# A change to a kernel

A Trainium2 kernel in raw Bass. Each change is traced through the code before it is run; then its result is given, and at the end why.

## The inputs

From the reference program:

~~~python
D_MODEL = 1024
BATCH = 1
SEQ = 256
DEPTH = 1
HEAD_DIM = 64
MIX_WIDTH = D_MODEL
RWKV_WIDTH = MIX_WIDTH // 2
MOBA_WIDTH = MIX_WIDTH - RWKV_WIDTH
RWKV_HEADS = RWKV_WIDTH // HEAD_DIM
MOBA_HEADS = MOBA_WIDTH // HEAD_DIM
DECAY_LORA = max(32, int(round(1.8 * D_MODEL ** 0.5 / 32)) * 32)
AAA_LORA = max(32, int(round(1.8 * D_MODEL ** 0.5 / 32)) * 32)
GATE_LORA = max(32, int(round(0.6 * D_MODEL ** 0.8 / 32)) * 32)
RWKV_LN_EPS = 64e-5
RWKV_PROJ = 3 * RWKV_WIDTH + DECAY_LORA + AAA_LORA + GATE_LORA
MOBA_PROJ = 3 * MOBA_WIDTH
IN_COLS = RWKV_PROJ + MOBA_PROJ
MOBA_BLOCK = 256
MOBA_TOPK = 3
MOBA_QUERY_CHUNK = 16
N_EXPERTS = 32
TOP_K = 4
D_FF = D_MODEL
SWIGLU_LIMIT = 7.0
SWIGLU_ALPHA = 1.702
EXPERT_ROWS = 128
NORM_EPS = 1e-6
N_MIXERS = 2
N_MEM = 256
MEM_HEADS = 4
MEM_HD = 64
SB_HEADS = 12
SB_HD = 64
SB_BLOCK = 128
HG_HEADS = 6
HG_DK = 128
HG_DV = 128
HG_CHUNK = 64
D_FF_2 = 4 * D_MODEL
D_MIX = SB_HEADS * SB_HD + MEM_HEADS * MEM_HD
LN_EPS = 1e-5
def setup_inputs(seed=0):
    out = dict(first_inputs(seed))
    for name, value in second_inputs(seed + 1).items():
        if name != "x":
            out[name + "_2"] = value
    return out
def setup_inputs(seed=0):
    import zlib
    import numpy as np
    out = dict(_drawn_inputs(seed))
    spreads = {}
    factors = {'norm1_g': 3.438,
     'rwkv_w_up': 8.0,
     'rwkv_k_k': 25.269,
     'rwkv_k_a': 3.539,
     'rwkv_ln_g': 18.589,
     'rwkv_ln_b': 45.591,
     'q_norm_g': 8.0,
     'k_norm_g': 8.0,
     'b_router': 30.878,
     'b_gate_up': 62.231,
     'b_down': 64.0,
     'ln_ffn_b_2': 2.782,
     'norm2_g': 4.894}
    for name, (base, spread) in spreads.items():
        noise = np.random.default_rng([zlib.crc32(name.encode()), seed]).standard_normal(out[name].shape)
        drawn = base * np.exp(spread * noise) if base else spread * noise
        out[name] = __import__('jax').numpy.asarray(drawn.astype(out[name].dtype))
    for name, factor in factors.items():
        out[name] = (out[name] * factor).astype(out[name].dtype)
    return out
~~~

## The kernel

This version passes the check below. Parts that the changes do not touch are left out, as marked.

~~~python
from contextlib import ExitStack
import math
import numpy as np
import concourse.bass as bass
from concourse import mybir
F32 = mybir.dt.float32
I32 = mybir.dt.int32
ALU = mybir.AluOpType
ACT = mybir.ActivationFunctionType
AX = mybir.AxisListType
P = 128
D = 1024
T = 256
KT = D // P
TT = T // P
HD = 64
RW = 512
RT = RW // P
LOW, GLOW = 64, 160
LORA = 2 * LOW + GLOW
E_N = 32
FF = 1024
SB_W = 768
FF2 = 4096
BIG = -1.0e30
EXP_HALF = math.exp(-0.5)
ATT_SCALE = HD ** -0.5
ALPHA = 2.0 ** 0.25
# ... lines 29 to 35 stand in the diff
CHUNKS_E = 6
N_MOE = E_N * CHUNKS_E
TOP_K = 4
N_ITEM = E_N + (T * TOP_K - 1) // CAP + 1
N_PRO = 22
LEVELS = [1, 2, 4, 8, 16, 32, 64]
ROW = {}
_r = 0
for _name, _n in [("b_ada", 48), ("c", 8), ("norm1_g", 8), ("norm2_g", 8), ("mu", 15), ("w0", 4), ("a0", 4),
                  ("k_k", 4), ("k_a", 4), ("r_k", 4), ("ln_g", 4), ("ln_b", 4), ("qn", 1), ("kn", 1)]:
    ROW[_name] = _r
    _r += _n
N_ROWS = _r
ROW2 = {"lnm_g": N_ROWS, "lnm_b": N_ROWS + 8, "lnf_g": N_ROWS + 16, "lnf_b": N_ROWS + 24}
N_ROWS2 = 32
N_FIRST = ROW["norm2_g"]
MILESTONES = {
    "tensor": [
        "par_turned", "xss", "mod_turned", "par2_turned", "lora_w", "lora_a", "lora_g", "kkss", "bonss", "qkss", "vturned",
        "biki_turned", "shift_0", "shift_1", "wsh_spread", "logits", "ranks",
    ],
    "scalar": [
        "sigc_ready", "h_ready", "tanh_ready", "gate_sig", "sg_ready", "a_ready", "kksq",
        "g_copied", "kk_norm", "decays", "fac_ready", "qk_rs", "vtok_ready", "biki_tok",
        "shift_out", "prob_e", "p1_copied",
    ],
    "vector": [
        "eps_ready", "xsq_d", "silc_ready", "mods_ready", "kk_raw", "q_ready", "fac_arg",
        "kk_ready", "rk_ready", "biki_ready", "qk_inv", "bonus_ready", "cen_ready", "y_ready",
        "shift_ready", "wsh_ready", "zeroed", "lbias_out", "neg_max", "sel_mask", "wt_ready", "npass_ready",
        "up_s0", "x_sums", "up_s1", "hid_s0", "up_s2", "hid_s1", "up_s3", "hid_s2", "up_s4", "hid_s3", "up_s5", "hid_s4",
        "up_s6", "hid_s5", "down_t0", "hid_s6", "down_t1", "hid_s7",
        "down_t2", "down_t3", "down_t4", "down_t5", "down_t6", "down_t7",
    ],
}
class Chain:
    def __init__(self, eng, sem):
        self.eng, self.sem, self.n = eng, sem, 0
    def add(self, ins):
        self.n += 1
        ins.then_inc(self.sem, 1)
    def wait(self):
        self.eng.wait_ge(self.sem, self.n)
    def link(self, ins):
        self.add(ins)
        self.wait()
def build(nc, a, out):
    ctx = ExitStack()
    with ctx:
        def sb(name, shape, dt=F32):
            return ctx.enter_context(nc.sbuf_tensor(name, shape, dt))
        sems = {}
        def S(name):
            if name not in sems:
                sems[name] = ctx.enter_context(nc.semaphore(name))
            return sems[name]
        passed = {e: 0 for e in MILESTONES}
        def mark(name):
            e = next(e for e in MILESTONES if name in MILESTONES[e])
            assert MILESTONES[e][passed[e]] == name, (e, name)
            passed[e] += 1
            return S(f"{e}_milestones"), 1
        def at(name):
            e = next(e for e in MILESTONES if name in MILESTONES[e])
            return S(f"{e}_milestones"), MILESTONES[e].index(name) + 1
        ring = sb("ring", [P, RING, SLOT])
        ident = sb("ident", [P, P])
        ones = sb("ones", [P, P])
        pos_tri = sb("pos_tri", [P, P])
        iota = sb("iota", [P, T])
        neg_tri = sb("neg_tri", [P, P])
        neg_ones = sb("neg_ones", [P, P])
        km = sb("km", [P, 2, T])
        vmem = sb("vmem", [P, 2, T])
        sb_neg = sb("sb_neg", [P, 3 * P])
        strip = sb("strip", [P, 62])
        par = sb("par", [P, N_ROWS + N_ROWS2])
        b_rout = sb("b_rout", [1, E_N])
        w_rout = sb("w_rout", [P, KT, E_N])
        id4 = sb("id4", [P, E_N])
# ... lines 116 to 141 left out
        hT = ring[:, 8, 0:KT * T].rearrange("p (k t) -> p k t", k=KT)
# ... lines 143 to 147 left out
        ws = ring[:, 4:8, :].rearrange("p a b -> p (a b)")
# ... lines 149 to 156 left out
        late = ring[:, 9, :]
# ... lines 158 to 193 left out
        sc_p = [view(work_f, 0, [2, 3 * P]), view(ring[:, 8, :], 0, [2, 3 * P])]
# ... lines 195 to 216 left out
        mod_acc = ([ring[:, 8, KT * T + 512 * i:KT * T + 512 * (i + 1)] for i in range(4)]
                   + [sb("mod_acc4", [P, 512])[:, :]]
                   + [ring[:, 8, 512 * i:512 * (i + 1)] for i in range(3)])
        x2sq = view(work_f, 1024, [KT, T])
        shift_d = view(work_f, 5384, [KT, P])
        act = view(work_f, 2048, [4, 2, CAP])
        act_tm = view(work_f, 2560, [512])
        xe = view(work_f, 3072, [4, 2, CAP])
        ended = view(work_f, 1024, [N_ITEM, E_N])[0:1, :, :]
        x_tm = mod_acc[4]
        ye = view(work_f, 3584, [512])
        sel = view(work_f, 4096, [TT, CAP])
        selw = view(work_f, 4224, [TT, 2, CAP])
        selT = view(work_f, 4480, [T])
        gt = view(work_f, 4736, [512])
        ut = view(work_f, 5248, [512])
        sgm = view(work_f, 5760, [512])
        one_e = view(work_f, 6272, [CAP])
        bgu = sb("bgu", [P, 512])[:, :]
        mem_tok = view(ws, 9984, [TT, D])
        memT = view(tok_f, 0, [KT, T])
        ws2 = ring[:, 3:7, :].rearrange("p a b -> p (a b)")
        sbq = view(ws2, 0, [6, T])
        sbk = view(ws2, 1536, [6, T])
        sbv = view(ws2, 3072, [TT, SB_W])
        qm = view(ws2, 4608, [2, T])
        ms = view(ws2, 5120, [4, T])
        mpt = view(ws2, 6144, [4, T])
        ee = [view(ws2, 7168 + 1024 * i, [2, 512]) for i in range(2)]
        sp = [view(ws2, 9216 + 1024 * i, [2, 512]) for i in range(2)]
        ln_rows = [view(ws2, 11264 + 1024 * j, [D]) for j in range(4)]
        hid = view(ws2, 0, [32, T])
        fr = view(ws2, 8192, [2, 2, T])
        dd = [view(work_f, 1024 * i, [2, 512]) for i in range(6)]
        hid_p = hid.rearrange("p (q a) t -> p q a t", a=2)
        s2m, s3m, s4m = [view(work_f, 2048 * j, [16, P]) for j in range(3)]
        spare = ring[:, 2, :]
        t_odd = [view(ws2, c0, [2, 512]) for c0 in (9216, 10240, 15360)]
        t_even = [view(spare, 1024 * j, [2, 512]) for j in range(3)]
        z_sums = [view(ws2, c0, [2, 512]) for c0 in (9216, 10240, 15360)]
        x_sums = [view(late, 1024 * j, [2, 512]) for j in range(3)]
        y_sums = [view(spare, 1024 * j, [2, 512]) for j in range(3)]
        wino = [z_sums, x_sums, y_sums]
        up_sums = [[v.rearrange("p a b -> p (a b)").rearrange("p (k n) -> p k n", k=4) for v in g]
                   for g in (y_sums, x_sums)]
        u_p1, u_2, u_3, u_4 = [view(spare, 3072 + 256 * j, [2, P]) for j in range(4)]
        x_t1, x_t2 = [view(late, 3072 + 512 * j, [4, P]) for j in range(2)]
        x_t3 = mod_acc[4].rearrange("p (k n) -> p k n", k=4)
        x_t4 = bgu.rearrange("p (k n) -> p k n", k=4)
        U_BANK = {1: (3, 0), 6: (0, 0), 2: (0, 1), 7: (1, 0), 5: (1, 1), 3: (2, 0), 4: (2, 1)}
        def up_part(i, pr):
            b, h = U_BANK[pr]
            return B((0 if i % 2 else 4) + b).rearrange("p (h q t) -> p h q t", h=2, q=2)[:, h, :, :]
        p1_out = view(ws2, 8192, [512])
        u2, u4 = view(spare, 3072, [512]), view(spare, 3584, [512])
        P_BANK = {1: 0, 6: 1, 5: 2, 2: 3, 3: 4, 7: 5, 4: 6}
        x3t = tok[:, :, :]
        def bank2(i):
            return B(i).rearrange("p (a b) -> p a b", a=2)
        def by_four(v):
            return v.rearrange("p (c q) -> p q c", c=4)
        def chunk_cols(w, c0, n):
            return w[:, c0:c0 + n].rearrange("(k p) n -> p k n", p=P)
        W_IN = [(1536, LORA), (512, 512), (0, 512), (1024, 512), (1824, 512), (2336, 512), (2848, 512)]
        MOBA_SMALL = [16, 52]
        PRO = ([("ada", i) for i in range(4)] + [("in", 0), ("in", 1)]
               + [v for i in range(5) for v in (("ada", 4 + i), ("in", 2 + i))]
               + [("mem", 0), ("ada", 9), ("out", 0), ("out", 1), ("ada", 10), ("ada", 11)])
        assert len(PRO) == N_PRO
        def pos(kind, i):
            return PRO.index((kind, i))
        def on_dve(n):
            return PRO[n][0] == "ada" and PRO[n][1] >= 4
        def halves_before(n):
            return 2 * sum(not on_dve(x) for x in range(n))
        def ada_rows(s):
            return ring[:, s, :].rearrange("p (k n) -> p k n", k=2)
        def pro_slot(n):
            return (n + 2) % PRO_RING
        def slot8(s, n=512):
            return ring[:, s, 0:KT * n].rearrange("p (k n) -> p k n", k=KT)
        def moe_slot(m):
# ... lines 299 to 306 stand in the diff
            return sum(len(W_SB[x]) if x < len(W_SB) else 1 for x in range(n % 4, n + 1, 4))
        block = ctx.enter_context(nc.Block())
        @block.sync
        def _(sp_):
            def load(dst, src, sem):
                nc.sync.dma_start(dst, src).then_inc(sem, 16)
            def pro_freed(n):
                if on_dve(n):
                    sp_.wait_ge(S("mod_acc"), PRO[n][1] - 3)
                else:
                    sp_.wait_ge(S("halves_used"), halves_before(n + 1))
            load(tok[:, :, :], a["x"][0].rearrange("(i p) d -> p i d", p=P), S("x_in"))
            for n in range(N_PRO):
                if n >= PRO_RING:
                    pro_freed(n - PRO_RING)
                s = pro_slot(n)
                kind, i = PRO[n]
                if n == 4:
                    load(mem_tok, a["mem_2"][0].rearrange("(i p) d -> p i d", p=P), S("mem_in"))
                if kind == "ada" and i < 4:
                    load(ada_rows(s), a["w_ada"][0, 2 * P * i:2 * P * (i + 1), 0:2048].rearrange("(k p) n -> p k n", p=P),
                         S(f"pro_in{s}"))
                elif kind == "ada":
                    load(slot8(s), chunk_cols(a["w_ada"][0], 512 * i, 512), S(f"pro_in{s}"))
                elif kind == "in":
                    c0, w = W_IN[i]
                    load(slot8(s, w), chunk_cols(a["w_in"][0], c0, w), S(f"pro_in{s}"))
                elif kind == "mem":
                    load(slot8(s), chunk_cols(a["w_mem_kv_2"][0], 0, 512), S(f"pro_in{s}"))
                else:
                    load(slot8(s), chunk_cols(a["w_out"][0], 512 * i, 512), S(f"pro_in{s}"))
                if n == 5:
                    load(wl[0:LOW, 0, :], a["rwkv_w_up"][0], S("wl_in"))
                    load(wl[LOW:P, 0, :], a["rwkv_a_up"][0], S("wl_in"))
                    load(wl[:, 1, :], a["rwkv_g_up"][0, 0:P, :], S("wl_in"))
                    load(wl[0:GLOW - P, 2, :], a["rwkv_g_up"][0, P:GLOW, :], S("wl_in"))
                if n == 9:
                    load(w_rout[:, :, :], a["w_router"][0].rearrange("(k p) n -> p k n", p=P), S("rout_in"))
                    load(b_rout[:, :], a["b_router"], S("rout_in"))
                    for q in range(4):
                        load(bgu[E_N * q:E_N * (q + 1), :], a["b_gate_up"][0, :, 512 * q:512 * (q + 1)], S("bias_in"))
            def moe_src(e, j):
                if j < 4:
                    h, c0 = j // 2, 2 * (j % 2)
                    return a["w_gate_up"][0, e, 512 * h:512 * (h + 1), :].rearrange(
                        "(p c) n -> p c n", c=4)[:, c0:c0 + 2, :]
                return a["w_down"][0, e, 512 * (j - 4):512 * (j - 3), :].rearrange("(p c) n -> p c n", c=4)
            def moe_src_dyn(e, j):
# ... lines 355 to 365 stand in the diff
                if s < 4:
                    pro_freed(N_PRO - PRO_RING + s)
                elif s < 8:
                    sp_.wait_ge(*at("y_ready"))
# ... lines 370 to 376 stand in the diff
                    sp_.wait_ge(S("e_gu"), g * 5 + [1, 2, 3, 5][j])
                else:
                    sp_.wait_ge(S("e_down"), g * 2 + (j - 3))
# ... lines 380 to 400 stand in the diff
                s = post_slot(n)
                if n < 4:
                    m = max(m for m in range(N_MOE) if moe_slot(m) == s)
                    freed(m % CHUNKS_E, g if m // CHUNKS_E == E_N - 1 else g_early)
                elif n < 9:
                    sp_.wait_ge(S("lin_done"), [2, 5, 6, 8, 10][n - 4])
                elif n < 11:
                    sp_.wait_ge(S("mix_done"), n - 6)
                elif n < 19:
                    sp_.wait_ge(S("up_done"), 2 * (n - 10))
                else:
                    sp_.wait_ge(S("down_used"), 2 * (n - 18))
                if n < 5:
                    c = 0
                    for c0, w in W_SB[n]:
                        load(slot8(s)[:, :, c:c + w], chunk_cols(a["w_in_sb_2"][0], c0, w), S(f"moe_in{s}"))
                        c += w
                elif n < 7:
                    load(slot8(s), chunk_cols(a["w_out_2"][0], 512 * (n - 5), 512), S(f"moe_in{s}"))
                elif n < 15:
                    load(slot8(s), chunk_cols(a["w_up_2"][0], 512 * (n - 7), 512), S(f"moe_in{s}"))
                else:
                    r0 = 512 * (n - 15)
                    load(ring[:, s, :].rearrange("p (k n) -> p k n", k=4),
                         a["w_down_2"][0, r0:r0 + 512, :].rearrange("(k p) n -> p k n", p=P), S(f"moe_in{s}"))
            for i in range(TT):
                for h in range(2):
                    sp_.wait_ge(S("out_ready"), 2 * i + h + 1)
                    nc.sync.dma_start(out[0, i * P:(i + 1) * P, 512 * h:512 * (h + 1)],
                                      tok[:, i, 512 * h:512 * (h + 1)]).then_inc(S("out_stored"), 16)
            sp_.wait_ge(S("out_stored"), 16 * 4)
        @block.gpsimd
        def _(g):
            ch = Chain(g, S("pool_chain"))
            g_ = nc.gpsimd
            g_.memset(prow3, 0.0).then_inc(S("pool_stage"), 1)
            ch.link(g_.memset(ident[:, :], 0.0))
            ch.link(g_.affine_select(out=ident[:, :], in_=ident[:, :], pattern=[[-1, P]], base=0, channel_multiplier=1,
                                     compare_op=ALU.not_equal, fill=1.0))
            ch.link(g_.memset(ones[:, :], 1.0))
            for b in range(2):
                ch.link(g_.memset(praw[b][:, :, 0:1], 0.0))
            g.sem_inc(S("pool_stage"), 1)
            ch.link(g_.memset(blk[:, :], 0.0))
            ch.link(g_.memset(id4[:, :], 0.0))
            ch.link(g_.memset(pos_tri[:, :], 1.0))
            ch.link(g_.memset(lvl, 0.0))
            ch.link(g_.memset(lvl0n, 0.0))
            ch.link(g_.memset(mask_b[:, 0:P], 1.0))
            ch.link(g_.memset(mask_b[:, P:2 * P], -1.0))
            ch.link(g_.memset(mask_k[:, :], 1.0))
            ch.link(g_.memset(neg_tri[:, :], -1.0))
            ch.link(g_.memset(neg_ones[:, :], -1.0))
            ch.link(g_.memset(sb_neg[:, :], 0.0))
            ch.wait()
            def select(v, pattern, base, mult, op, fill=0.0):
                ch.link(g_.affine_select(out=v, in_=v, pattern=pattern, base=base, channel_multiplier=mult,
                                        compare_op=op, fill=fill))
            for q in range(4):
                select(id4[:, :], [[-1, E_N]], -E_N * q, 1, ALU.not_equal, 1.0)
            ch.link(g_.memset(blk[0:HD, 0:HD], 1.0))
            ch.link(g_.memset(blk[HD:P, HD:P], 1.0))
            select(pos_tri[:, :], [[1, P]], 0, -1, ALU.is_gt)
            for m in (mask_b, mask_k):
                select(m[:, 0:P], [[1, P]], 0, -1, ALU.is_gt)
                select(m[:, P:2 * P], [[1, P]], 0, -1, ALU.is_ge)
            select(neg_tri[:, :], [[-1, P]], 0, 1, ALU.is_ge)
            select(sb_neg[:, 0:T], [[1, T]], 0, -1, ALU.is_gt, BIG)
            select(sb_neg[:, T:3 * P], [[1, P]], 0, -1, ALU.is_gt, BIG)
            ch.link(g_.iota(iota[:, :], pattern=[[1, T]], base=0, channel_multiplier=0,
                           allow_small_or_imprecise_dtypes=True))
            ch.link(g_.iota(alibi[:, 0:P], pattern=[[1, P]], base=0, channel_multiplier=-1,
                           allow_small_or_imprecise_dtypes=True))
            ch.link(g_.iota(alibi[:, P:3 * P], pattern=[[1, T]], base=-P, channel_multiplier=-1,
                           allow_small_or_imprecise_dtypes=True))
            for n, b in enumerate(LEVELS):
                v = lvl[:, n, :].rearrange("p (j x) -> p j x", x=2 * b)[:, :, b:2 * b]
                ch.link(g_.memset(v, -1.0 if n == 0 else 1.0))
            ch.link(g_.memset(lvl0n.rearrange("p (j x) -> p j x", x=2)[:, :, 0:1], -1.0))
            ch.wait()
# ... lines 481 to 514 left out
        def _(pe):
# ... lines 516 to 532 left out
            def arrived(n):
                pe.wait_ge(S(f"pro_in{pro_slot(n)}"), 16 * (sum(pro_slot(x) == pro_slot(n) for x in range(n + 1))))
# ... lines 535 to 568 left out
            def proj(n, job):
# ... lines 570 to 572 left out
                for half in range(2):
# ... lines 574 to 578 left out
                    for jj in range(2):
                        j = 2 * half + jj
                        m = min(P, w0 - j * P)
                        if m <= 0:
                            continue
# ... lines 584 to 948 left out
                        last = mm(B(0)[CAP * h:CAP * (h + 1), :], sel[:, ti, :],
                                  tok[:, ti, 512 * h:512 * (h + 1)], start=ti == 0, stop=ti == TT - 1)
                last.then_inc(S("e_gather"), 1)
            def turn_x(g):
                pe.wait_ge(S("e_xtm"), g)
                for c in range(4):
                    last = tr(B(0)[:, c * P:(c + 1) * P], x_tm[:, c * P:(c + 1) * P])
                last.then_inc(S("e_xturn"), 1)
            def scatter():
                for c in range(4):
                    for h in range(2):
                        m = 4 * h + c
                        last = mm(bank2(4 + m // 2)[:, m % 2, :], ye[CAP * h:CAP * (h + 1), c * P:(c + 1) * P],
                                  selT[CAP * h:CAP * (h + 1), :], start=False, stop=False,
                                  skip_group_check=True)
                return last
            pe.wait_ge(S("h2tok_d"), 4)
            gather(1)
            zero(4)
            pe.wait_ge(*at("npass_ready"))
            zero(5)
            turn_x(1)
            pe.wait_ge(S("bias_in"), 16 * 5)
            pg = pe.alloc_register("pe_pg")
            pe.reg_mov(pg, 0)
            def expert(pieces, landed, passes):
                slots = [moe_slot(m) for m in pieces]
                n = pe.value_load(passes, min_val=1, max_val=T // CAP)
                with pe.Fori(0, n):
                    g = pe.snap(pg)
                    pe.reg_add(pg, pg, 1)
                    pe.wait_ge(S("e_one"), g + 1)
                    pe.wait_ge(S("e_xe"), g + 1)
                    pe.wait_ge(S("e_selT"), g + 1)
                    for u in range(2):
                        for h in range(2):
                            r0 = E_N * (2 * u + h)
                            mm(B(1 + u)[CAP * h:CAP * (h + 1), :], one_e[r0:r0 + E_N, :], bgu[r0:r0 + E_N, :],
                               start=True, stop=False)
                    def gate_up(k, u):
                        w = ring[:, slots[k // 2], :].rearrange("p (k n) -> p k n", k=2)
                        for h in range(2):
                            c0 = FF * u + 512 * h
                            ins = mm(B(1 + u)[CAP * h:CAP * (h + 1), :], xe[:, k % 4, k // 4, :],
                                     w[:, k % 2, c0:c0 + 512], start=False, stop=k == KT - 1)
                        return ins
                    for c in range(3):
                        landed(c)
                        for k in (2 * c, 2 * c + 1):
                            for u in range(2):
                                last = gate_up(k, u)
                        last.then_inc(S("e_gu"), 1)
                    landed(3)
                    for u in range(2):
                        for k in (6, 7):
                            last = gate_up(k, u)
                        last.then_inc(S("e_gu"), 1)
                    gather(g + 2)
                    pe.wait_ge(S("e_ye"), g + 1)
                    scatter()
                    pe.wait_ge(S("e_act"), g + 1)
                    for c in range(4):
                        last = tr(B(3)[:, c * P:(c + 1) * P], act_tm[:, c * P:(c + 1) * P])
                    last.then_inc(S("e_actturn"), 1)
                    pe.wait_ge(S("e_selw"), g + 1)
                    for ti in range(TT):
                        last = tr(B(1)[:, ti * P:(ti + 1) * P], selw[:, ti, :, :].rearrange("p a b -> p (a b)"))
                    last.then_inc(S("e_selturn"), 1)
                    turn_x(g + 2)
                    pe.wait_ge(S("e_actT"), g + 1)
                    for h in range(2):
                        mm(B(3)[CAP * h:CAP * (h + 1), :], one_e[0:E_N, :], b_down[:, 512 * h:512 * (h + 1)],
                           start=True, stop=False)
                    for k in range(KT):
                        if k % 4 == 0:
                            landed(4 + k // 4)
                        w = ring[:, slots[4 + k // 4], :].rearrange("p (k n) -> p k n", k=4)
                        for h in range(2):
                            last = mm(B(3)[CAP * h:CAP * (h + 1), :], act[:, k % 4, k // 4, :],
                                      w[:, k % 4, 512 * h:512 * (h + 1)], start=False, stop=k == KT - 1)
# ... lines 1029 to 1046 stand in the diff
            pe.wait_ge(S("e_selT"), g + 1)
            scatter().then_inc(S("moe_done"), 1)
            def arrived2(n):
                pe.wait_ge(S(f"moe_in{post_slot(n)}"), 16 * (moe_loads(post_slot(n)) + post_count(n)))
            def post_w(n):
                return slot8(post_slot(n))
            evac = [("lin_a", 1), ("lin_a", 2), ("lin_d", 1), ("lin_d", 2), ("lin_a", 3), ("lin_a", 4),
                    ("lin_d", 3), ("lin_d", 4), ("lin_d", 5), ("lin_d", 6)]
            def job_bank(j):
                if j >= 2:
                    pe.wait_ge(S(evac[j - 2][0]), evac[j - 2][1])
                return j % 2
            def lin_rows(j, n, c0):
                b = job_bank(j)
                arrived2(n)
                for jj in range(2):
                    for k in range(KT):
                        if j == 0 and jj == 0:
                            pe.wait_ge(S("x3"), k + 1)
                        last = mm(bank2(b)[:, jj, :], post_w(n)[:, k, c0 + jj * P:c0 + (jj + 1) * P], xT[:, k, :],
                                  start=k == 0, stop=k == KT - 1)
                last.then_inc(S("lin_done"), 1)
            def sb_scores(i):
                for par_ in range(2):
                    b, p0 = 2 + 2 * (i % 2) + par_, HD * par_
                    q, k = sbq[p0:p0 + HD, i, :], sbk[p0:p0 + HD, i, :]
                    mm(B(b)[:, 0:T], k[:, 0:P], q, start=True, stop=False, skip_group_check=True)
                    last = mm(B(b)[:, T:3 * P], k[:, P:T], q[:, P:T], start=False, stop=False, skip_group_check=True)
                last.then_inc(S("sb_s"), 1)
            def sb_sums(i):
                pe.wait_ge(S("sb_sp"), i + 1)
                for par_ in range(2):
                    b = 2 + 2 * (i % 2) + par_
                    mm(B(b)[:, 0:3 * P], neg_tri[:, :], sp[i % 2][:, par_, 0:3 * P], start=False, stop=False,
                       skip_group_check=True)
                    last = mm(B(b)[:, P:T], neg_ones[:, :], sp[i % 2][:, par_, T:3 * P], start=False, stop=True,
                              skip_group_check=True)
                last.then_inc(S("sb_acc"), 1)
            def sb_out(i):
                pe.wait_ge(S("sb_w"), i + 1)
                o = B([0, 1, 6, 7, 2, 3][i])
                for par_ in range(2):
                    h, p0 = 2 * i + par_, HD * par_
                    mm(o[p0:p0 + HD, 0:T], sbv[:, 0, h * HD:(h + 1) * HD], dd[i][:, par_, 0:T],
                       start=True, stop=False, skip_group_check=True)
                    last = mm(o[p0:p0 + HD, P:T], sbv[:, 1, h * HD:(h + 1) * HD], dd[i][:, par_, T:3 * P],
                              start=False, stop=True, skip_group_check=True)
                last.then_inc(S("sb_o"), 1)
            def mem_scores(i):
                for par_ in range(2):
                    p0 = HD * par_
                    for ti in range(TT):
                        last = mm(B(6 + par_)[:, ti * T:(ti + 1) * T], qm[p0:p0 + HD, i, ti * P:(ti + 1) * P],
                                  km[p0:p0 + HD, i, :], start=True, stop=True)
                last.then_inc(S("mem_s"), 1)
            def mem_turn(i):
                pe.wait_ge(S("mem_p"), i + 1)
                for par_ in range(2):
                    for mi in range(2):
                        for ti in range(TT):
                            last = tr(B(6 + par_)[:, (mi * 2 + ti) * P:(mi * 2 + ti + 1) * P],
                                      ms[:, 2 * par_ + ti, mi * P:(mi + 1) * P])
                last.then_inc(S("mem_t"), 1)
            def mem_values(i):
                pe.wait_ge(S("mem_tc"), i + 1)
                for par_ in range(2):
                    h, p0 = 2 * i + par_, HD * par_
                    for mi in range(2):
                        last = mm(B(6)[p0:p0 + HD, 0:T], vmem[:, mi, h * HD:(h + 1) * HD], mpt[:, 2 * par_ + mi, :],
                                  start=mi == 0, stop=mi == 1)
                last.then_inc(S("mem_o"), 1)
            pe.wait_ge(S("act_free"), 1)
            lin_rows(0, 0, 0)
            lin_rows(1, 0, T)
            pe.wait_ge(S("lin_a"), 1)
            mem_scores(0)
            lin_rows(2, 1, 0)
            for b in range(4):
                for jj in range(2):
                    for i in range(TT):
# ... lines 1127 to 1200 left out
            def up_first(job, i):
                for jj in range(2):
                    for k in range(KT):
                        if job == 0 and jj == 0 and i == 1:
                            pe.wait_ge(S("x4_d" if k & 2 else "x4_a"), k // 4 * 2 + k % 2 + 1)
                        c0 = (2 * job + jj) * P
                        last = mm(bank2(job)[:, jj, i * P:(i + 1) * P], post_w(7)[:, k, c0:c0 + P],
# ... lines 1208 to 1248 left out
            def down_piece(t):
                return ring[:, post_slot(15 + t), :].rearrange("p (q a h n) -> p q a h n", q=2, a=2, h=2)
# ... lines 1251 to 1280 left out
        def _(ac):
# ... lines 1282 to 1305 left out
            for name, key in [("qn", "q_norm_g"), ("kn", "k_norm_g")]:
                for c0 in (0, HD):
                    dma(prow3[ROW[name] - N_FIRST:ROW[name] - N_FIRST + 1, c0:c0 + HD], a[key], S("par_in"))
# ... lines 1309 to 1409 left out
            def moba_exp(i):
                ac.wait_ge(S("moba_m"), i + 1)
                o = MOBA_SMALL[i % 2]
                for par_ in range(2):
                    for ti in range(TT):
                        v = sc_p[i % 2][:, par_, 0:P] if ti == 0 else sc_p[i % 2][:, par_, P:3 * P]
                        c0 = o + ti * 2 + par_
                        last = A(v, v, ACT.Exp, bias=small[:, c0:c0 + 1], scale=ATT_SCALE,
                                 accum_out=small[:, c0 + 4:c0 + 5])
# ... lines 1419 to 1616 left out
        def _(ve):
# ... lines 1618 to 1641 left out
            def ada_sum(r, bank):
                ve.wait_ge(S("ada_turned"), r + 1)
                c0 = 16 * (r + 1)
                V.tensor_tensor(mods[:, c0:c0 + 16].rearrange("p (g j) -> p j g", g=4),
                                B(bank).rearrange("p (j g r) -> p j g r", j=4, g=4)[:, :, :, 0],
                                par[:, c0:c0 + 16].rearrange("p (g j) -> p j g", g=4), ALU.add)\
# ... lines 1648 to 1662 left out
            def mix_chunk(pr, dst, mu0, widths, copied):
# ... lines 1664 to 1667 left out
                full = sum(w == P for w in widths)
                ch.add(V.tensor_tensor(k2[:, 0:full, :], pr[:, 0:full, 0:T], pr[:, 0:full, 1:T + 1], ALU.subtract))
                if full < n:
                    w = widths[-1]
                    ch.add(V.tensor_tensor(k2[0:w, full, :], pr[0:w, full, 0:T], pr[0:w, full, 1:T + 1],
# ... lines 1673 to 1679 left out
            def mod_piece(x, k0=0, k1=KT):
                n = pos("ada", x)
                w, acc = slot8(pro_slot(n)), mod_acc[x - 4]
                if k0 == 0:
                    ve.wait_ge(S(f"pro_in{pro_slot(n)}"), 16 * sum(pro_slot(y) == pro_slot(n) for y in range(n + 1)))
# ... lines 1685 to 2074 left out
            def up_weight_sums(i):
# ... lines 2076 to 2079 left out
                ve.wait_ge(S(f"moe_in{post_slot(n)}"), 16 * (moe_loads(post_slot(n)) + post_count(n)))
# ... lines 2081 to 2114 left out
            def weight_sums(t):
                n = 15 + t
                w = ring[:, post_slot(n), :].rearrange("p (q a h n) -> p q a h n", q=2, a=2, h=2)
                b11, b12, b21, b22 = w[:, :, 0, 0, :], w[:, :, 0, 1, :], w[:, :, 1, 0, :], w[:, :, 1, 1, :]
                t1, t2, t4 = wino[t % 3]
                ve.wait_ge(S(f"moe_in{post_slot(n)}"), 16 * (moe_loads(post_slot(n)) + post_count(n)))
# ... lines 2121 to 2211 left out
def kernel(**inputs):
# ... lines 2213 to 2216 left out
    for name, value in inputs.items():
        if name in _UNUSED:
            continue
# ... lines 2220 to 2226 left out
~~~

## The check

Each version is built for the chip and then run in the instruction-level simulator with its race detector on. The run must end, and the outputs must be finite and agree with the reference within bounds. A version can fail by a data race, a semaphore race, a deadlock, NaN or inf, wrong values, a read of memory that it has not written, or a refusal by the build. The simulator fills memory that was never written with NaN and refuses most reads of bytes that still belong to an earlier tile.

## Change 1, to the kernel above

~~~diff
--- before.py
+++ after.py
@@ -29,7 +29,7 @@
 CAP = 64
 RING = 10
 PRO_RING = 4
-FILL = [2, 3, 7, 4, 5, 6, 0, 1, 9, 8]
+FILL = [2, 3, 4, 5, 6, 7, 0, 1, 8, 9]
 POST_SLOTS = [7, 0, 1, 8]
 SLOT = 4096
 UNROLL = 5
@@ -299,8 +299,15 @@
             return FILL[m % RING]
         W_SB = [[(2304, T), (0, T)], [(768, 512)], [(256, 512)], [(1280, 512)], [(1792, 512)]]
         N_POST = len(W_SB) + 2 + 8 + 8
+        def moe_whole(m):
+            return m >= RING and m % CHUNKS_E < 4 and m // CHUNKS_E < E_N - 1
+        def moe_sem(m):
+            return moe_slot(m) - (m % CHUNKS_E in (1, 3) and m // CHUNKS_E < E_N - 1)
+        def moe_landed(m):
+            last = m + (m % CHUNKS_E in (0, 2)) if m < RING or moe_whole(m) else m
+            return sum(moe_sem(x) == moe_sem(m) and not (moe_whole(x) and x % 2) for x in range(last + 1))
         def moe_loads(s):
-            return sum(moe_slot(m) == s for m in range(N_MOE))
+            return sum(moe_sem(x) == s and not (moe_whole(x) and x % 2) for x in range(N_MOE))
         def post_slot(n):
             return POST_SLOTS[n % 4]
         def post_count(n):
@@ -355,11 +362,13 @@
                 if j < 4:
                     h, c0 = j // 2, 2 * (j % 2)
                     return a["w_gate_up"][0, bass.ds(e, 1), 512 * h:512 * (h + 1), :].rearrange(
-                        "o (p c) n -> p (o c) n", c=4)[:, c0:c0 + 2, :]
+                        "o (p c) n -> p (o c) n", c=4)
                 return a["w_down"][0, bass.ds(e, 1), 512 * (j - 4):512 * (j - 3), :].rearrange(
                     "o (p c) n -> p (o c) n", c=4)
             def moe_dst(m):
                 s, j = moe_slot(m), m % CHUNKS_E
+                if moe_whole(m):
+                    return ring[:, s:s + 2, :].rearrange("p a (k n) -> p (a k) n", k=2)
                 return ring[:, s, :].rearrange("p (k n) -> p k n", k=2 if j < 4 else 4)
             for m in range(RING):
                 s = moe_slot(m)
@@ -370,7 +379,7 @@
                 elif s == 8:
                     sp_.wait_ge(*at("logits"))
                     sp_.wait_ge(S("mod_sum"), 2)
-                load(moe_dst(m), moe_src(m // CHUNKS_E, m % CHUNKS_E), S(f"moe_in{moe_slot(m)}"))
+                load(moe_dst(m), moe_src(m // CHUNKS_E, m % CHUNKS_E), S(f"moe_in{moe_sem(m)}"))
             sp_.wait_ge(*at("npass_ready"))
             def freed(j, g):
                 if j < 4:
@@ -380,21 +389,28 @@
             def last_of(e):
                 return sp_.value_load(last_pass[0:1, bass.ds(e, 1)], min_val=0, max_val=N_ITEM - 2)
             step = UNROLL * CHUNKS_E
-            full = (N_MOE - RING) // step
+            full = (N_MOE - RING) // step - 1
             with sp_.Fori(0, full) as i:
                 for c in range(step):
                     m = RING + c
                     if c % CHUNKS_E == 0:
                         g = last_of(i * UNROLL + c // CHUNKS_E)
-                    freed(c % CHUNKS_E, g)
+                    if moe_whole(m) and m % 2:
+                        continue
+                    freed(c % CHUNKS_E + moe_whole(m), g)
                     load(moe_dst(m), moe_src_dyn(i * UNROLL + m // CHUNKS_E, m % CHUNKS_E),
-                         S(f"moe_in{moe_slot(m)}"))
+                         S(f"moe_in{moe_sem(m)}"))
             for c in range(full * step, N_MOE - RING):
                 m = RING + c
                 if c % CHUNKS_E == 0:
                     g = last_of(c // CHUNKS_E)
-                freed(c % CHUNKS_E, g)
-                load(moe_dst(m), moe_src(m // CHUNKS_E, m % CHUNKS_E), S(f"moe_in{moe_slot(m)}"))
+                if moe_whole(m) and m % 2:
+                    continue
+                freed(c % CHUNKS_E + moe_whole(m), g)
+                if moe_whole(m):
+                    load(moe_dst(m), moe_src_dyn(m // CHUNKS_E, m % CHUNKS_E), S(f"moe_in{moe_sem(m)}"))
+                else:
+                    load(moe_dst(m), moe_src(m // CHUNKS_E, m % CHUNKS_E), S(f"moe_in{moe_sem(m)}"))
             g_early = last_of(E_N - 2)
             g = last_of(E_N - 1)
             for n in range(N_POST):
@@ -1029,18 +1045,18 @@
                         if k % 4 == 3:
                             last.then_inc(S("e_down"), 1)
             rounds = E_N // UNROLL
-            per_round = UNROLL * CHUNKS_E // RING
             with pe.Fori(0, rounds) as i:
                 for j in range(UNROLL):
                     pieces = range(CHUNKS_E * j, CHUNKS_E * (j + 1))
                     def landed(c):
                         m = pieces[c]
-                        pe.wait_ge(S(f"moe_in{moe_slot(m)}"), i * (16 * per_round) + 16 * (m // RING + 1))
+                        a_round = moe_landed(m + 2 * UNROLL * CHUNKS_E) - moe_landed(m + UNROLL * CHUNKS_E)
+                        pe.wait_ge(S(f"moe_in{moe_sem(m)}"), i * (16 * a_round) + 16 * moe_landed(m))
                     expert(pieces, landed, npass[0:1, bass.ds(i * UNROLL + j, 1)])
             for e in range(rounds * UNROLL, E_N):
                 pieces = range(CHUNKS_E * e, CHUNKS_E * (e + 1))
                 def landed(c):
-                    pe.wait_ge(S(f"moe_in{moe_slot(pieces[c])}"), 16 * (pieces[c] // RING + 1))
+                    pe.wait_ge(S(f"moe_in{moe_sem(pieces[c])}"), 16 * moe_landed(pieces[c]))
                 expert(pieces, landed, npass[0:1, e:e + 1])
             g = pe.snap(pg)
             pe.wait_ge(S("e_ye"), g + 1)
~~~

### Trace

1. Hunks in order.
 - FILL becomes [2,3,4,5,6,7,0,1,8,9]: the slot of every MoE piece, preload order included.
 - New `moe_whole`, `moe_sem`, `moe_landed`; `moe_loads` now counts by semaphore.
 - `moe_src_dyn` returns all four rows per partition for j<4; `moe_dst` spans `ring[:, s:s+2, :]` for whole pieces.
 - Preload signals `moe_in{moe_sem(m)}`.
 - SP loop: `full` is one lower, odd whole pieces are skipped, `freed` is shifted by one for whole pieces, and the tail uses the dynamic source.
 - PE `landed` waits on `moe_sem` and `moe_landed`.

2. Slots. Whole pieces start at even m with j = 0 or 2. FILL at even index 0,2,4,6,8 gives 2,4,6,0,8, and the odd neighbours give 3,5,7,1,9. Each pair is therefore `s, s+1`, and `s:s+2` never exceeds 10. First whole piece: m=12 (m=10, 11 are j=4, 5) in slots 4,5. Last: m=182 (e=30, j=2), again slots 4,5.

3. Shapes. Destination: [128,2,4096] as `p (a k) n`, k=2. Strides are a=4096 and k=2048, so they merge into [128,4,2048]. Source: `512*h:512*(h+1)` split `(p c)` with c=4 gives [128,4,2048]. Rows c=0,1 land in slot s and c=2,3 in s+1. The old pieces had `c0 = 2*(j%2)`, the same placement, and PE reads `slots[k // 2]` with `k % 2`. Each partition moves 32 KiB contiguously, under the 64 KiB row length where the Trainium skill warns about descriptor splitting. Is a full-width source ever paired with a one-slot destination? `moe_src_dyn` with j<4 is called only for whole pieces: in the Fori, static m is 10..39, e at most 6, and the tail tests `moe_whole(m)`. Expert 31 goes through `moe_src`, which keeps its slice. Closed.

4. SP loop bounds. step=30; (192-10)//30-1 = 5. Trip i=4 reaches expert 20+6=26, below 31. One more trip would have reached m=189 in expert 31 and treated it as whole, which is why `full` drops. The tail runs c=150..181, m=160..191. Its first c is divisible by 6, so `g = last_of(25)` is loaded, and m-10=150 is expert 25. Period 30 is a multiple of 10 and of 6, so slots and kinds repeat. In the tail `bass.ds` receives a plain integer with width 1, giving an `o` of size 1; expert 27..30 is in bounds.

5. Refill against reads. Does a double-width load overwrite a neighbour still being read?
 - m=12 into slots 4,5, held by m=2,3: c=2, `freed(3,g)` waits e_gu ≥ 5g+5, after both j=2 and j=3 matmuls.
 - m=14 into 6,7, held by m=4,5: c=4, `freed(5,g)` waits e_down ≥ 2g+2, after all down matmuls.
 - m=10 into slot 2, held by m=0: `freed(0,g)`, 5g+1. m=11 into slot 3, held by m=1: 5g+2.
 - m=20 whole into 2,3, held by m=10,11 (j=4,5 of expert 1): c=10, `freed(5)`.
 - m=186 into slot 0, held by the first half of m=176 (j=2): `freed(2)`, 5g+3, and the third e_gu increment follows k=4,5. m=187 into slot 1: `freed(3)`.
 The increments sit on matmuls, which the Trainium skill's TensorE page says complete in program order. `g` is refreshed only where c%6==0, and those pieces (j=4) are never skipped. Closed.

6. Counts, first round. sem 2: x=0,1 give 2 increments of 16. `moe_landed(0)`: last=1, count 2, wait 32; `moe_landed(1)` = 2. m=10: 3, wait 48. m=20: 4. m=30: 5. a_round for m=0 is landed(60)-landed(30) = 8-5 = 3, and landed(30)-landed(0) = 5-2 = 3, so the line is straight from i=0.
 sem 4: 2,3 → 2; 12 → 3; 22 → 4; 32 → 5; slope 3. sem 6: m=4 → 1, 14 → 2, 24 → 3, 34 → 4. sem 0: 6,7 → 2; 16, 26, 36 → 3, 4, 5. sem 8: 8,9 → 2; 18, 28, 38.
 Odd semaphores: sem 3 first gets m=11 (count 1), then 41 (2), slope 1. sem 7: m=5, 35, 65, slope 1. sem 5 from m=23, sem 1 from 17, sem 9 from 29, each slope 1. The old `per_round` of 3 would be wrong for these; `a_round` handles each.

7. Counts, last round. i=5 reaches m=179, expert 29, all still periodic. Experts 30 and 31 are static. m=180: last=181, whole, sem 2. Expert 31 has slots 0,1,8,9,2,3 and semaphores of the same numbers, with last=m. The SP signals through the same `moe_sem`, and both skip exactly the odd whole pieces.

8. Shared semaphore. The Trainium skill's DMA page warns that two DMAs in flight on one semaphore can fill each other's count. For x=0 and 1 the wait is for the full 32, so neither half can stand in for the other. Can m=10's increment on sem 2 help satisfy a wait for 32? It is issued only after e_gu reached 5g+1, which follows PE's own wait for 32 in `landed(0)`. PE's `landed(1)`, again 32 on sem 2, may run while m=10 is counting up to 48. The value is already at least 32 and never falls, so no different increment meets it. The same holds for m=22 against `landed(1)` of m=13 (48) and for m=186 against `landed(3)` of m=177. Extra passes repeat satisfied waits, and refills follow the last pass. Closed by the order wait 32, matmul, e_gu, load.

9. Preload order. Slots 4..7 wait for `y_ready` as a group, and 2,3,0,1 use the same `pro_freed` numbers 20,21,18,19. Slot 8 keeps `logits` and `mod_sum` ≥ 2. Slot 9 has no wait of its own and formerly came before slot 8's waits; it now comes after them, which is stricter. Nothing printed before `logits` needs slot 9's load, and the gathering expert code follows in PE order. No cycle is visible.

10. Progress. Expert e needs issue up to m=6e+5, which needs m-10 = 6(e-1)+1 freed by the previous expert. The pair at 6e+2 needs 6(e-2)+5. Both precede PE's need.

11. Hand-over. POST_SLOTS 7,0,1,8 have last holders 185 (e30, j5), 186, 187, 188. The code computes these through `moe_slot` and `freed`, with g_early for 185. Their own semaphores are 7,0,1,8, and `moe_loads(s)` counts precisely the increments on each. `arrived2` and the DVE waits use that total. The later phase's views over slots 2..6 and 9 are used after the expert passes; their omitted writers are not judged here. The largest count stays about 20 loads plus post loads per semaphore.

12. Five extra straight-line `value_load`s are added on SP. The register limit is not stated in the Trainium skill; the growth is small.

13. Weighing. No fault was met. The riskiest access is the double-slot load over two earlier pieces, closed by `freed(c % CHUNKS_E + moe_whole(m), g)`. The next is the sem 2 wait overlapped by m=10's increment, closed by the preceding wait for the same value. The forecast is that the version passes, with a small residue for that overlap and for the builder's treatment of the integer `bass.ds`.

Verdict before the run: it passes the check (chance of passing: 85 in 100).

### Result

The version passed the check. It also gave the right result on a Trainium2 chip.

## Why change 1 passed

A near version failed with a semaphore race:

~~~text
SemaphoreRace: PE (I-3086) waits for semaphore $116 moe_in0 >= 320, which can be met by SP (I-529) (incremented it to 320) and also by SP (I-533) (incremented it to 336): on hardware the wait may pass after either.
~~~

From that version to this one:

~~~diff
--- before.py
+++ after.py
@@ -303,5 +303,5 @@
             return m >= RING and m % CHUNKS_E < 4 and m // CHUNKS_E < E_N - 1
         def moe_sem(m):
-            return moe_slot(m) - (m % CHUNKS_E in (1, 3))
+            return moe_slot(m) - (m % CHUNKS_E in (1, 3) and m // CHUNKS_E < E_N - 1)
         def moe_landed(m):
             last = m + (m % CHUNKS_E in (0, 2)) if m < RING or moe_whole(m) else m
~~~

The easiest place to break was expert 31, the one expert beyond the preload whose gate/up pieces still arrive as separate half loads. `moe_sem` folds an odd piece onto its neighbour's semaphore, and `and m // CHUNKS_E < E_N - 1` exempts expert 31. Without that term, m=186 (slot 0) and m=187 (slot 1) both signal `moe_in0`.

The near message fits exactly. Slot 0 holds m=6, 16, ..., 186, which is 19 loads; m=7 adds one, so m=186 brings the semaphore to 20×16 = 320, and m=187 would bring it to 336. For expert 31 `moe_landed` takes `last = m`, so PE waits for 320 at m=186. Nothing makes SP hold m=187 until that wait has passed or until m=186's load has completed: it waits only on `freed(3, g)` for expert 29's last pass. The instruction ids are not printed in the code, but the two values identify the pair.

Now m=187 signals `moe_in1`. The preloaded pairs still share a semaphore safely, because their wait covers both halves (32). The rule comes from the message, and the Trainium skill's DMA page agrees: engine completions of a second DMA in flight can fill the count of the first.

The trace in hindsight. The forecast was right. Steps 6 to 8 decided it: recounted, 32 covers both preloaded halves, sem 2 rises by 3 a round, and odd semaphores rise by 1. Step 7 records that expert 31 has "semaphores of the same numbers", the deciding fact, yet never asks what happens if m=186 and m=187 share one; step 8 tests other overlaps only. The result settles step 12's doubt about registers and step 13's doubts about the sem 2 overlap and the integer `bass.ds`. Step 11 left the writers of the later views unjudged because their lines are omitted.

To carry over. When paired loads are merged onto one semaphore, find each pair still issued as two loads, and check that its wait covers both increments, that each half has its own semaphore, or that the second load is ordered after the first half's wait or after the first load's completion, the last unmerged pieces included.
